# A change to a kernel

A Trainium2 kernel in Tile for eight cores. Each change is traced through the code before it is run; then its result is given, and at the end why.

## The inputs

From the reference program:

~~~python
D_MODEL = 1024
BATCH = 1
SEQ = 256
DEPTH = 2
N_MOD = 6
CONV_CH = 512
CONV_WIDTH = 31
N_HEADS = 8
HEAD_DIM = 64
ATTN_W = N_HEADS * HEAD_DIM
IDX_HEADS = 8
IDX_DIM = 32
TOPK_MAX = 256
Q_BLOCK = 128
ROPE_THETA = 10000.0
INDEX_SCALE = (IDX_DIM ** -0.5) * (IDX_HEADS ** -0.5)
N_BRANCH = 2
N_GROUPS = 4
EXPERTS_PER_GROUP = 8
N_EXPERTS = N_GROUPS * EXPERTS_PER_GROUP
TOP_K_INNER = 2
D_EXPERT = 256
EPS = 1e-6
IN_SIZES = (CONV_CH, CONV_CH, ATTN_W, HEAD_DIM, HEAD_DIM, IDX_HEADS * IDX_DIM, IDX_DIM, IDX_HEADS, N_BRANCH * D_MODEL)
N_IN = 2 * CONV_CH + ATTN_W + 2 * HEAD_DIM + IDX_HEADS * IDX_DIM + IDX_DIM + IDX_HEADS + N_BRANCH * D_MODEL
kernel_name = "hybrid_conformer_dsa_hmoe_adaln"
_drawn_inputs = setup_float32
def setup_float32(seed: int = 0) -> dict:
    key = jax.random.key(0)
    ks = jax.random.split(key, 32)
    f32 = jnp.float32
    def nrm(k, shape, scale):
        return jax.random.normal(k, shape, f32) * scale
    D = D_MODEL
    return {
        "x": nrm(ks[0], (BATCH, SEQ, D), 1.0),
        "c": nrm(ks[1], (BATCH, D), 1.0),
        "w_ada": nrm(ks[2], (DEPTH, D, N_MOD * D), 0.5 * D ** -0.5),
        "b_ada": nrm(ks[3], (DEPTH, N_MOD * D), 0.02),
        "g_norm1": 1.0 + nrm(ks[4], (DEPTH, D), 0.02),
        "w_in": nrm(ks[5], (DEPTH, D, N_IN), D ** -0.5),
        "q_norm_g": 1.0 + nrm(ks[6], (DEPTH, HEAD_DIM), 0.02),
        "k_norm_g": 1.0 + nrm(ks[7], (DEPTH, HEAD_DIM), 0.02),
        "conv_w": nrm(ks[8], (DEPTH, CONV_WIDTH, CONV_CH), CONV_WIDTH ** -0.5),
        "conv_b": nrm(ks[9], (DEPTH, CONV_CH), 0.02),
        "conv_ln_g": 1.0 + nrm(ks[10], (DEPTH, CONV_CH), 0.02),
        "conv_ln_b": nrm(ks[11], (DEPTH, CONV_CH), 0.02),
        "w_conv_out": nrm(ks[12], (DEPTH, CONV_CH, D), CONV_CH ** -0.5),
        "b_conv_out": nrm(ks[13], (DEPTH, D), 0.02),
        "w_attn_out": nrm(ks[14], (DEPTH, ATTN_W, D), ATTN_W ** -0.5),
        "w_out": nrm(ks[15], (DEPTH, D, D), D ** -0.5),
        "g_norm2": 1.0 + nrm(ks[16], (DEPTH, D), 0.02),
        "w_group": nrm(ks[17], (DEPTH, D, N_GROUPS), D ** -0.5),
        "b_group": nrm(ks[18], (DEPTH, N_GROUPS), 0.01),
        "w_router": nrm(ks[19], (DEPTH, D, N_EXPERTS), D ** -0.5),
        "b_router": nrm(ks[20], (DEPTH, N_EXPERTS), 0.01),
        "w_gate": nrm(ks[21], (DEPTH, N_EXPERTS, D, D_EXPERT), D ** -0.5),
        "w_up": nrm(ks[22], (DEPTH, N_EXPERTS, D, D_EXPERT), D ** -0.5),
        "w_down": nrm(ks[23], (DEPTH, N_EXPERTS, D_EXPERT, D), D_EXPERT ** -0.5),
    }
def setup_float32(seed=0):
    import zlib
    import numpy as np
    out = dict(_drawn_inputs(seed))
    spreads = {}
    factors = {'g_norm1': 5.105,
     'q_norm_g': 8.0,
     'k_norm_g': 8.0,
     'conv_b': 6.818,
     'conv_ln_g': 5.895,
     'conv_ln_b': 8.0,
     'b_conv_out': 8.0,
     'g_norm2': 3.167,
     'b_group': 8.0,
     'b_router': 6.659}
    for name, (base, spread) in spreads.items():
        noise = np.random.default_rng([zlib.crc32(name.encode()), seed]).standard_normal(out[name].shape)
        drawn = base * np.exp(spread * noise) if base else spread * noise
        out[name] = __import__('jax').numpy.asarray(drawn.astype(out[name].dtype))
    for name, factor in factors.items():
        out[name] = (out[name] * factor).astype(out[name].dtype)
    return out
def setup_inputs():
    return {k: jnp.asarray(v).astype(jnp.bfloat16) for k, v in setup_float32(0).items()}
~~~

## The kernel

This version passes the check below. Parts that the changes do not touch are left out, as marked.

~~~python
import numpy as np
import concourse.bass as bass
from concourse import mybir
F32 = mybir.dt.float32
BF = mybir.dt.bfloat16
F16 = mybir.dt.float16
I32 = mybir.dt.int32
AF = mybir.ActivationFunctionType
ALU = mybir.AluOpType
AX = mybir.AxisListType
G8 = [list(range(8))]
ALL = ("core_a", "core_b", "hbm")
BIG = 1e30
REPL = -3e38
EPS = 1e-6
# ... lines 16 to 30 left out
def _tables():
# ... lines 32 to 48 left out
    ident = np.eye(128, dtype=np.float32)
# ... lines 50 to 64 left out
    own = np.stack([c64, s64, c32, s32], 1).reshape(128, 4, 8, 32).transpose(2, 0, 1, 3).copy()
# ... lines 66 to 75 left out
def kernel(tc, ins, outs):
    nc = tc.nc
    V, S, PE, GP, SP = nc.vector, nc.scalar, nc.tensor, nc.gpsimd, nc.sync
# ... lines 79 to 85 left out
    with ExitStack() as es:
        cst = es.enter_context(tc.sbuf_pool(name="cst", bufs=1))
# ... lines 88 to 95 left out
            def tile(self, shape, dt, name=None, tag=None, bufs=None):
                n = int(np.prod(shape[1:])) * (4 if dt == F32 else 2)
                if tag is None or tag in self.keep or n < 128:
                    return pool_a.tile(shape, dt, name=name, tag=tag or name, bufs=bufs or 1)
                cls, nb = (("r1k", 8) if n <= 1024 else ("r2k", 5) if n <= 2048 else ("r4k", 3) if n <= 4096 else ("r8k", 2))
                return pool_a.tile(shape, dt, name=name, tag=cls, bufs=nb)
        pool_a = act
        act = Act()
        def pt(shape, dt=F32, name="pst"):
            return ps.tile(shape, dt, name=name, tag="ps")
        def warm(n):
            t = pt([128, 2, 128], name="warm")
            for _ in range(n):
                PE.matmul(t[:], lhsT=identb, rhs=identb.unsqueeze(1).broadcast_to([128, 2, 128]), start=True, stop=True)
        after = [None]
        def ld(out, in_):
            d = SP.dma_start(out=out, in_=in_)
            if after[0] is not None:
                tc.add_manual_dep(d.ins, after[0].ins.name, mybir.DependencyInfo(mybir.DependencyClass.Sync, mybir.DependencyReason.DATA), reason="load window")
            return d
        crow = cst.tile([8, 128], BF, name="crow")
        SP.dma_start(out=crow[:], in_=ins["c"][0, :].rearrange("(r p) -> r p", p=128))
        cb = cst.tile([128, cb_np.shape[1]], BF, name="cb")
        SP.dma_start(out=cb[:, 0:128], in_=cb_d[:, 0:128])
        identb = cb[:, 0:128]
        rep = cb[0:32, 128:256]
        tri = cb[:, 256:384]
        iota = cb[:, 384:448]
        w_ada = {}
        def load_ada(l, pieces=range(4)):
            if l not in w_ada:
                w_ada[l] = wp1.tile([128, 8, 768], BF, name="w_ada", tag="w_ada")
            for hh in pieces:
                ld(w_ada[l][:, 2 * hh:2 * hh + 2, :], ins["w_ada"][l, 256 * hh:256 * hh + 256, :].rearrange("(c p) n -> p c n", p=128))
        xrow = cst.tile([32, 1024], BF, name="xrow", tag="xrow")
        rows1 = cst.tile([48, 128], BF, name="rows1")
        rows2 = cst.tile([94, 128], BF, name="rows2")
        r2 = rows2[:].rearrange("r (a p) -> r a p", a=2)
        load_ada(0, [0])
        ld(xrow[:], ins["x"][0, :, :])
        ld(rows1[32:44, :], ins["b_ada"][:, :].rearrange("l (r p) -> (l r) p", p=128))
        load_ada(0, [1])
        ld(rows1[0:16, :], ins["g_norm1"][:, :].rearrange("l (r p) -> (l r) p", p=128))
        ld(rows1[16:32, :], ins["g_norm2"][:, :].rearrange("l (r p) -> (l r) p", p=128))
        load_ada(0, [2])
        ld(rows1[44:48, :].rearrange("l (a p) -> l a p", a=2)[0:2], ins["q_norm_g"][:, :].unsqueeze(1).broadcast_to([2, 2, 64]))
        ld(rows1[46:48, :].rearrange("l (a p) -> l a p", a=2), ins["k_norm_g"][:, :].unsqueeze(1).broadcast_to([2, 2, 64]))
        load_ada(0, [3])
        ld(r2[32:94], ins["conv_w"][:, :, :].rearrange("l r p -> (l r) p").unsqueeze(1).broadcast_to([62, 2, 64]))
        ld(r2[0:16], ins["conv_ln_g"][:, :].rearrange("l (r p) -> (l r) p", p=64).unsqueeze(1).broadcast_to([16, 2, 64]))
        ld(r2[16:32], ins["conv_ln_b"][:, :].rearrange("l (r p) -> (l r) p", p=64).unsqueeze(1).broadcast_to([16, 2, 64]))
        cf = cst.tile([128, cf_np.shape[1]], F32, name="cf")
        idf = cst.tile([128, 128], F32, name="idf")
        V.tensor_copy(out=idf[:], in_=identb)
        id2 = cst.tile([128, 64], BF, name="id2")
        V.tensor_tensor(out=id2[:], in0=cb[:, 0:64], in1=cb[:, 64:128], op=ALU.add)
        ident = idf[:]
        perm64, perm32 = (cf[:, 128 * i:128 * i + 128] for i in range(2))
        dup32 = [cf[0:32, 256 + 128 * i:384 + 128 * i] for i in range(2)]
        dup64 = [cf[0:64, 512 + 128 * i:640 + 128 * i] for i in range(2)]
        selj, mask2, mask4 = cf[:, 768:800], cf[:, 800:802], cf[:, 802:806]
        hj, ht = cf[32:40, 806:810], cf[32:40, 810:812]
        own = cst.tile([128, 4, 32], F32, name="own")
        onesb = cst.tile([1, 256], BF, name="onesb")
# ... lines 160 to 167 stand in the diff
        V.memset(onesh[:], 1.0)
        ones64 = cst.tile([64, 128], F32, name="ones64")
        V.memset(ones64[:], 1.0 / 64)
        epst = cst.tile([128, 1], F32, name="epst")
        V.memset(epst[:], EPS)
        eps64 = cst.tile([128, 1], F32, name="eps64")
        V.memset(eps64[:], 64 * EPS)
        mhalf = cst.tile([128, 2], F32, name="mhalf")
        V.memset(mhalf[:], -0.5)
        dume = cst.tile([1, 1], F32, name="dume")
        hhs = []
        for e in range(4):
            t = cst.tile([128, 2, 2, 64], F16, name=f"hh{e}")
            GP.memset(t[:], 0.0)
            hhs.append(t)
        W = {}
        wi = ins["w_in"]
        def kc(ap):
            return ap.rearrange("(c p) n -> p c n", p=128)
        def load_w1(l, halves=(0, 1)):
            if 0 in halves:
                W[l] = dict(qkvi=wp1.tile([128, 8, 936], BF, name="w_qkvi", tag="w_qkvi"))
            qkvi = W[l]["qkvi"]
            for hh in halves:
                ld(qkvi[:, 4 * hh:4 * hh + 4, 512:936], kc(wi[l, 512 * hh:512 * hh + 512, 1536:1960]))
        def load_q(l):
            for hh in range(2):
                ld(W[l]["qkvi"][:, 4 * hh:4 * hh + 4, 0:512], kc(wi[l, 512 * hh:512 * hh + 512, 1024:1536]))
        def load_ab(l):
            ab = wp1.tile([128, 8, 2, 64], BF, name="w_ab", tag="w_ab")
            ld(ab[:, :, 0, :], kc(wi[l, :, bass.ds(pid * 64, 64)]))
            ld(ab[:, :, 1, :], kc(wi[l, :, bass.ds(pid * 64 + 512, 64)]))
            W[l].update(ab=ab)
        def load_w2(l):
            gt = wp1.tile([128, 8, 2, 128], BF, name="w_gt", tag="w_gt")
            ld(gt[:, :, 0, :], kc(wi[l, :, bass.ds(pid * 128 + 1960, 128)]))
            ld(gt[:, :, 1, :], kc(wi[l, :, bass.ds(pid * 128 + 2984, 128)]))
            co = wp1.tile([128, 8, 128], BF, name="w_co", tag="w_co")
            for v in range(2):
                ld(co[64 * v:64 * v + 64], ins["w_conv_out"][l, :, :].rearrange("(b p) n -> p b n", p=64))
            ao = wp1.tile([128, 4, 128], BF, name="w_ao", tag="w_ao")
            ld(ao[:], kc(ins["w_attn_out"][l, :, :]))
            W[l].update(gt=gt, co=co, ao=ao)
        def load_rt(l):
            rt = wp1.tile([128, 8, 36], BF, name="w_rt", tag="w_rt")
            ld(rt[:, :, 0:4], kc(ins["w_group"][l, :, :]))
            ld(rt[:, :, 4:36], kc(ins["w_router"][l, :, :]))
            W[l].update(rt=rt)
        def load_w3(l, pieces=range(4)):
            if "wo" not in W[l]:
                W[l]["wo"] = wp1.tile([128, 8, 1024], BF, name="w_o", tag="w_o")
            wo = W[l]["wo"]
            for hh in pieces:
                ld(wo[:, 2 * hh:2 * hh + 2, :], kc(ins["w_out"][l, 256 * hh:256 * hh + 256, :]))
# ... lines 222 to 239 left out
        def xchg(out, in_, kind, pat):
            with tc.collective(replica_groups=G8, shared_outs=[out[:]], sems=1) as cc:
                (recv,) = cc.sems
                n = cc.remote_dma_broadcast_einops(out[:], in_[:], remote_sem=recv, **{kind: pat})
                return cc.wait_inc(recv, n, acquire=[out[:]])
        def rsq(dst, src, eps=epst, exp_next=False):
            y0 = act.tile(list(dst.shape), F32, name="rsy", tag="rsy")
            S.activation(y0[:], src[:], AF.Sqrt, bias=eps[:dst.shape[0]])
            if exp_next:
                S.activation(dume[:], epst[0:1], AF.Exp)
            V.reciprocal(out=dst[:], in_=y0[:])
        def split(hi, lo, src):
            V.tensor_copy(out=hi, in_=src)
            V.tensor_tensor(out=lo, in0=src, in1=hi, op=ALU.subtract)
        def transposed(rows, n, nm):
            p = pt([128, n])
            PE.matmul(p[:], lhsT=rows[:], rhs=identb[0:n, 0:n], start=True, stop=True)
            col = cst.tile([128, n], F32, name=nm)
# ... lines 258 to 263 left out
        V.scalar_tensor_tensor(out=sc[:], in0=th[:], scalar=1.0, in1=ccol, op0=ALU.add, op1=ALU.mult)
        sc2 = act.tile([128, 8], F32, name="c_s2")
        V.tensor_scalar(out=sc2[:], in0=sc[:], scalar1=0.5, scalar2=None, op0=ALU.mult)
        chl = cst.tile([128, 8, 2], F16, name="chl")
# ... lines 268 to 280 left out
        def ada_fin(l):
            pm = ada_p[l]
            mo = cst.tile([128, 6], F32, name=f"modo{l}")
            V.tensor_reduce(out=mo[:], in_=pm[:].rearrange("p m a b -> p m (a b)"), axis=AX.X, op=ALU.add)
            mo2 = cst.tile([128, 6], F32, name=f"modp{l}")
            d = V.tensor_tensor(out=mo2[:], in0=mo[:], in1=bacol[l], op=ALU.add)
            ma = cst.tile([128, 8, 6], F32, name=f"moda{l}")
# ... lines 288 to 290 left out
        def ada_use(l):
            m = moda[l]
            for i, (j, g) in enumerate(((8, g1col[l]), (32, g2col[l]))):
                A = cst.tile([128, 8], F32, name=f"A{l}{i}")
                V.scalar_tensor_tensor(out=A[:], in0=m[:, j:j + 8], scalar=1.0, in1=g, op0=ALU.add, op1=ALU.mult)
                modA[(l, i)] = A
            hg = cst.tile([128, 8], F32, name=f"hg{l}")
            V.tensor_scalar(out=hg[:], in0=m[:, 16:24], scalar1=0.5, scalar2=None, op0=ALU.mult)
            hgate[l] = hg
        cau = cst.tile([32, 256], F32, name="cau", tag="cau")
        caub = cst.tile([32, 256], BF, name="caub")
        brow = cst.tile([1, 2, 64 + 128 + 36], BF, name="brow")
        col2b = cst.tile([128, 62], BF, name="col2b")
        lnh = cst.tile([64, 32], F32, name="lnh")
        dgs = {}
        def build_dg(i, a=0, b=31):
            if a == 0:
                dgs[i] = wp1.tile([128, 31, 64], BF, name="dg", tag="dg")
            GP.tensor_tensor(out=dgs[i][:, a:b], in0=id2[:].unsqueeze(1).broadcast_to([128, b - a, 64]),
                             in1=col2b[:, 31 * i + a:31 * i + b].unsqueeze(2).broadcast_to([128, b - a, 64]), op=ALU.mult)
        def norm_stats(x):
            sq = act.tile([128, 8, 32], F32, name="sq", tag="sq")
            S.activation(sq[:], x[:], AF.Square)
            return sq
        def norm_sum(sq):
            rd = act.tile([128, 32], F32, name="rd", tag="rd")
            V.tensor_reduce(out=rd[:], in_=sq[:].rearrange("p c t -> p t c"), axis=AX.X, op=ALU.add)
# ... lines 318 to 320 left out
        def norm_scale(x, l, i):
            xA = act.tile([128, 8, 32], F32, name="xA", tag="xA")
            V.tensor_tensor(out=xA[:], in0=x[:], in1=modA[(l, i)][:].unsqueeze(2).broadcast_to([128, 8, 32]), op=ALU.mult)
            return xA
        def norm_apply(xA, rs, l, i, nm):
            t2 = act.tile([128, 8, 32], F32, name="t2", tag="t2")
            V.tensor_tensor(out=t2[:], in0=xA[:], in1=rs[:].unsqueeze(1).broadcast_to([128, 8, 32]), op=ALU.mult)
            ho = act.tile([128, 2, 8, 32], F16, name=nm, tag=nm)
            shb = moda[l][:, 24 * i:24 * i + 8].unsqueeze(2).broadcast_to([128, 8, 32])
            V.tensor_tensor(out=ho[:, 0], in0=t2[:], in1=shb, op=ALU.add)
            t3 = act.tile([128, 8, 32], F32, name="t3", tag="t3")
            V.tensor_tensor(out=t3[:], in0=t2[:], in1=shb, op=ALU.add)
            V.tensor_tensor(out=ho[:, 1], in0=t3[:], in1=ho[:, 0], op=ALU.subtract)
            return ho
        def norm_h(x, l, i, nm):
# ... lines 336 to 340 left out
            warm(14)
# ... lines 342 to 346 left out
        V.tensor_copy(out=x[:], in_=px[:])
# ... lines 348 to 351 left out
        col1 = cst.tile([128, 48], F32, name="col1")
# ... lines 353 to 362 left out
        after[0] = ada_fin(0)
        p2 = pt([128, 94])
        PE.matmul(p2[:], lhsT=rows2[:], rhs=identb[0:94, 0:94], start=True, stop=True)
        xchg(*ada_t[0], "repeat", "R p f -> S p R f")
# ... lines 367 to 372 left out
        ld(brow[:, :, 0:64], ins["conv_b"][:, :].unsqueeze(0))
        ld(brow[:, :, 64:192], ins["b_conv_out"][:, :].unsqueeze(0))
        ld(brow[:, :, 192:196], ins["b_group"][:, :].unsqueeze(0))
        ld(brow[:, :, 196:228], ins["b_router"][:, :].unsqueeze(0))
        V.tensor_scalar(out=col2b[:], in0=p2[:, 32:94], scalar1=0.5, scalar2=None, op0=ALU.mult)
        V.tensor_scalar(out=lnh[:], in0=p2[0:64, 0:32], scalar1=0.5, scalar2=None, op0=ALU.mult)
        ctq, ctk = [], []
        def build_ct(l):
            for lst, nm, j in ((ctk, "ctk", 46), (ctq, "ctq", 44)):
                ct = cst.tile([128, 2, 32], F32, name=f"{nm}{l}")
                GP.tensor_scalar(out=ct[:], in0=own[:, 0:2, :], scalar1=col1[:, j + l:j + l + 1], scalar2=None, op0=ALU.mult)
# ... lines 384 to 386 left out
        warm(17)
        S.copy(cf[:, 256:768], cfb[:, 256:768])
        S.copy(cf[:, 0:256], cfb[:, 0:256])
        S.copy(cf[:, 768:], cfb[:, 768:])
        ada_use(0)
        ho = norm_apply(norm_scale(x, 0, 0), rs0, 0, 0, "ho")
        for l in range(2):
# ... lines 394 to 398 left out
            xchg(hah, ho[:, 0], "repeat", "R p c t -> S p R c t")
            if l == 0:
                build_dg(0, 16, 31)
            KV = [(k, v) for v in range(2) for k in range(8)]
            HA = (hah, hal)
            def comb(p, shape, nm):
                t = act.tile(shape, F32, name=nm, tag=nm)
                pat = "p m v t -> p m t v" if len(shape) == 3 else "p v t -> p t v"
                V.tensor_reduce(out=t[:], in_=p[:].rearrange(pat), axis=AX.X, op=ALU.add)
# ... lines 408 to 420 left out
            V.tensor_tensor(out=ic[:], in0=ikw[0:32].unsqueeze(1).broadcast_to([32, 2, 32]), in1=own[0:32, 2:4, :], op=ALU.mult)
            kv0 = comb(pkv, [128, 32], "kv0")
            ks = act.tile([64, 32], F32, name="ks", tag="ks")
            S.activation(ks[:], kv0[0:64], AF.Square)
            kc2 = act.tile([64, 2, 32], F32, name="kc2", tag="kc2")
            V.tensor_tensor(out=kc2[:], in0=kv0[0:64].unsqueeze(1).broadcast_to([64, 2, 32]), in1=ctk[l][0:64], op=ALU.mult)
# ... lines 427 to 447 left out
            for i in range(2):
                V.tensor_tensor(out=iqc[:, i], in0=iq0[:], in1=own[:, 2 + i, :].unsqueeze(1).broadcast_to([128, 2, 32]), op=ALU.mult)
            iwm = act.tile([40, 4, 32], F32, name="iwm", tag="iwm")
            V.tensor_tensor(out=iwm[32:40], in0=ikw[32:40].unsqueeze(1).broadcast_to([8, 4, 32]), in1=hj.unsqueeze(2).broadcast_to([8, 4, 32]), op=ALU.mult)
            piqr = pt([128, 2, 32])
            for i, pm_ in enumerate((ident, perm32)):
                PE.matmul(piqr[:], lhsT=pm_, rhs=iqc[:, i], start=i == 0, stop=i == 1)
            piw = pt([128, 2])
            PE.matmul(piw[:], lhsT=iwm[32:40].rearrange("p j q -> p (j q)"), rhs=ht, start=True, stop=True)
            iqb = act.tile([128, 2, 4, 32], F32, name="iqb", tag="iqb")
            for t in range(2):
                after[0] = V.tensor_tensor(out=iqb[:, t], in0=piqr[:, t].unsqueeze(1).broadcast_to([128, 4, 32]), in1=mask4.unsqueeze(2).broadcast_to([128, 4, 32]), op=ALU.mult)
            if l == 0:
                load_q(0)
                load_w2(0)
                load_ada(1)
            else:
                load_w2(1)
                load_rt(1)
                load_w3(1, range(3))
                gcol = cst.tile([128, 1], F32, name="gcol")
                SP.dma_start(out=gcol[:], in_=moda[1][:, bass.ds(pid + 40, 1)])
            iw = act.tile([128, 2], F32, name="iw", tag="iw")
            V.tensor_copy(out=iw[:], in_=piw[:])
            selw = act.tile([128, 2, 32], F32, name="selw", tag="selw")
            for t in range(2):
                V.tensor_scalar(out=selw[:, t], in0=selj, scalar1=iw[:, t:t + 1], scalar2=None, op0=ALU.mult)
            pvo = pt([32, 64])
            PE.matmul(pvo[:], lhsT=kv0[64:128], rhs=ident[64:128, 64:128], start=True, stop=True)
            psc = psy.tile([32, 256], F32, name="psc", tag="yp1")
            PE.matmul(psc[:], lhsT=ident[0:32, 0:32], rhs=cau[:], start=True, stop=False)
            vo = act.tile([32, 64], F32, name="vo", tag="vo")
            S.copy(vo[:], pvo[:])
            vt = act.tile([128, 2, 64], F32, name="vt", tag="vt")
            with tc.collective(replica_groups=G8, shared_outs=[kia[:], hal[:], vt[:]], sems=3) as cc:
                nk = cc.remote_dma_broadcast_einops(kia[:], kvs[:], remote_sem=cc.sems[0], repeat="R p f t -> S p R f t")
                nl = cc.remote_dma_broadcast_einops(hal[:], ho[:, 1], remote_sem=cc.sems[1], repeat="R p c t -> S p R c t")
                nv = cc.remote_dma_broadcast_einops(vt[:], vo[:], remote_sem=cc.sems[2], repeat="R (p u) d -> S (R p) u d", sizes=dict(u=2))
                cc.wait_inc(cc.sems[0], nk, acquire=[kia[:]])
                cc.wait_inc(cc.sems[1], nl, acquire=[hal[:]])
                cc.wait_inc(cc.sems[2], nv, acquire=[vt[:]])
            gh = act.tile([128, 286], F16, name="gh", tag="gh")
            GP.memset(gh[:, 0:30], 0.0)
            if l == 0:
                build_ct(1)
            rel = act.tile([128, 2, 256], F32, name="rel", tag="rel")
            prl = [pt([128, 256]) for t in range(2)]
            for t in range(2):
                PE.matmul(prl[t][:], lhsT=iqb[:, t].rearrange("p j q -> p (j q)"), rhs=kia[:, :, 1, :], start=True, stop=True)
            S.activation(rel[:, 0, :], prl[0][:], AF.Relu)
            V.tensor_scalar(out=rel[:, 1, :], in0=prl[1][:], scalar1=0.0, scalar2=None, op0=ALU.max)
            for t in range(2):
                PE.matmul(psc[:], lhsT=selw[:, t], rhs=rel[:, t, :], start=False, stop=t == 1)
            ab(1)
            tb = act.tile([64, 256], F32, name="tb", tag="tb")
            S.activation(tb[:], pab[64:128, :], AF.Tanh, scale=0.5)
            glu = act.tile([64, 256], F32, name="glu", tag="glu")
# ... lines 505 to 511 stand in the diff
            def topk(it):
                m8 = act.tile([32, 8], F32, name="m8", tag="m8", bufs=2)
                src = psc if it == 0 else wk
                V.max(out=m8[:], in_=src[:])
                V.match_replace(out=wk[:], in_to_replace=m8[:], in_values=src[:], imm_value=REPL)
            pg = psy.tile([128, 2, 256], F32, name="pg", tag="yp2")
            tg = act.tile([128, 2, 256], F32, name="tg", tag="tg")
            gmm = [(g, k, v) for g in range(2) for k, v in KV]
            def gates(n):
# ... lines 521 to 529 stand in the diff
                warm(8)
            pq = psy.tile([128, 4, 2, 32], F32, name="pq", tag="yp3")
            for m in range(4):
                mm_own(pq[:, m], 128 * m, 128)
            ql = act.tile([128, 2, 4, 32], F32, name="ql", tag="ql")
            for v in range(2):
                S.copy(ql[:, v], pq[:, :, v])
            q0 = act.tile([128, 4, 32], F32, name="q0", tag="q0")
            GP.tensor_tensor(out=q0[:], in0=ql[:, 0], in1=ql[:, 1], op=ALU.add)
            qc = act.tile([128, 2, 4, 32], F32, name="qc", tag="qc")
            for i in range(2):
                GP.tensor_tensor(out=qc[:, i], in0=q0[:], in1=ctq[l][:, i].unsqueeze(1).broadcast_to([128, 4, 32]), op=ALU.mult)
            qsb = act.tile([128, 4, 2, 32], F32, name="qsb", tag="qsb")
            for e in range(2):
                S.activation(qsb[:, :, e], q0[:], AF.Square, scale=mask2[:, e:e + 1])
            maddb = act.tile([32, 256], BF, name="maddb", tag="maddb")
            V.tensor_scalar(out=maddb[:], in0=wk[:], scalar1=REPL, scalar2=-BIG, op0=ALU.not_equal, op1=ALU.mult)
# ... lines 547 to 553 stand in the diff
            conv(0, 16)
            pqr = pt([128, 4, 32])
            for i, pm_ in enumerate((ident, perm64)):
                PE.matmul(pqr[:], lhsT=pm_, rhs=qc[:, i], start=i == 0, stop=i == 1)
            pqn = pt([128, 2])
            for t in range(2):
                PE.matmul(pqn[:, t:t + 1], lhsT=qsb[:, 2 * t:2 * t + 2].rearrange("p a e q -> p (a e q)"), rhs=ones1[:], start=True, stop=True)
            qb = act.tile([128, 4, 2, 32], F32, name="qb", tag="qb")
            for e in range(2):
                S.activation(qb[:, :, e, :], pqr[:], AF.Copy, scale=mask2[:, e:e + 1])
            qn = act.tile([128, 2], F32, name="qn", tag="qn")
            S.activation(qn[:], pqn[:], AF.Identity, bias=eps64[:])
            qsc = act.tile([128, 2], F32, name="qsc", tag="qsc")
            GP.tensor_tensor(out=qsc[:], in0=qn[:], in1=mhalf[:], op=ALU.pow)
            nqsc = act.tile([128, 2], F32, name="nqsc", tag="nqsc")
            GP.tensor_scalar(out=nqsc[:], in0=qsc[:], scalar1=-1.0, scalar2=None, op0=ALU.mult)
# ... lines 570 to 582 stand in the diff
            else:
                load_w3(1, [3])
                load_e(1, 0)
            pS = [psy.tile([128, 256], F32, name=f"pS{t}", tag=f"yp{t}") for t in range(2)]
            for t in range(2):
                PE.matmul(pS[t][:], lhsT=qb[:, 2 * t:2 * t + 2].rearrange("p a e q -> p (a e q)"), rhs=kia[:, :, 0, :], start=True, stop=False)
                PE.matmul(pS[t][:], lhsT=rep, rhs=caub[:], start=False, stop=False)
# ... lines 590 to 597 stand in the diff
            for t in range(2):
                mx = act.tile([128, 1], F32, name="mx", tag="mx", bufs=2)
                V.tensor_reduce(out=mx[:], in_=pS[t][:], axis=AX.X, op=ALU.max)
                nm = act.tile([128, 1], F32, name="nmx", tag="nmx", bufs=2)
# ... lines 602 to 626 stand in the diff
                pp = pt([128, 256])
                for t in range(2):
                    PE.matmul(pp[:, 128 * t:128 * t + 128], lhsT=P[:, t, u::2], rhs=dgi[:, t, :], start=True, stop=True)
                if u == 0:
# ... lines 631 to 637 stand in the diff
            pTv = pT[:].rearrange("p u (a e q) -> p u a e q", e=2, q=32)
# ... lines 639 to 645 stand in the diff
            V.tensor_tensor(out=xn[:], in0=xg[:], in1=lnh[:, 16 + 8 * l:24 + 8 * l].unsqueeze(2).broadcast_to([64, 8, 32]), op=ALU.add)
            xt = act.tile([64, 8, 32], F32, name="xt", tag="xt")
            S.activation(xt[:], xn[:], AF.Tanh)
            cz = act.tile([64, 8, 32], F32, name="cz", tag="cz")
            V.scalar_tensor_tensor(out=cz[:], in0=xt[:], scalar=1.0, in1=xn[:], op0=ALU.add, op1=ALU.mult)
            czh = act.tile([128, 8, 32], F16, name="czh", tag="czh")
            S.copy(czh[0:64], cz[:])
            V.tensor_tensor(out=czh[64:128], in0=cz[:], in1=czh[0:64], op=ALU.subtract)
            n = cc3.remote_dma_broadcast_einops(oa[:], oh_[:], remote_sem=cc3.sems[0], repeat="R p v h q -> S p R v h q")
            n = cc3.remote_dma_broadcast_einops(cza[:], czh[:], remote_sem=cc3.sems[1], repeat="R p b t -> S p R b t")
            cc3.wait_inc(cc3.sems[0], n, acquire=[oa[:]])
            wcz = cc3.wait_inc(cc3.sems[1], n, acquire=[cza[:]])
            blk3.__exit__(None, None, None)
            after[0] = wcz
            load_g(l, l)
            S.activation(tg[:], pg[:], AF.Tanh, scale=0.5)
            dum = act.tile([1, 1], F32, name="dum", tag="dum")
            S.activation(dum[:], epst[0:1], AF.Sqrt)
            pya = pt([128, 256])
            for b in range(4):
                for v in range(2):
                    PE.matmul(pya[:], lhsT=w["ao"][:, b, :], rhs=oa[:, :, v, b, :], start=(b, v) == (0, 0), stop=(b, v) == (3, 1))
            mc = act.tile([128, 256], F32, name="mc", tag="mc")
            V.scalar_tensor_tensor(out=mc[:], in0=tg[:, 1, :], scalar=1.0, in1=pya[:], op0=ALU.add, op1=ALU.mult)
            pyc = psy.tile([128, 256], F32, name="pyc", tag="yp3")
            PE.matmul(pyc[:], lhsT=brow[:, l, 64:192], rhs=onesb[:], start=True, stop=False)
            for b in range(8):
                PE.matmul(pyc[:], lhsT=w["co"][:, b, :], rhs=cza[:, :, b, :], start=False, stop=b == 7)
            ma = act.tile([128, 256], F32, name="ma", tag="ma")
            V.scalar_tensor_tensor(out=ma[:], in0=tg[:, 0, :], scalar=1.0, in1=pyc[:], op0=ALU.add, op1=ALU.mult)
            V.tensor_tensor(out=ma[:], in0=ma[:], in1=mc[:], op=ALU.add)
            mh = act.tile([128, 8, 2, 32], F16, name="mh", tag="mh")
            mav = ma[:].rearrange("p (s t) -> p s t", t=32)
            split(mh[:, :, 0, :], mh[:, :, 1, :], mav)
            mo = act.tile([128, 8, 2, 32], F16, name="mo", tag="mo")
            warm(11)
            wmo = xchg(mo, mh, "rearrange", "R p S v t -> S p R v t")
            after[0] = wmo
            if l == 0:
                load_rt(0)
                load_u(0, 0)
                load_d(0, 0)
                load_gu(0, 1)
            else:
                load_u(1, 1)
                load_d(1, 1)
                load_gu(1, 2)
            x1 = act.tile([128, 8, 32], F32, name="x1", tag="x", bufs=2)
            for hf in range(2):
                cs = slice(4 * hf, 4 * hf + 4)
                pw = pt([128, 4, 2, 32])
                for m in range(4):
                    for k in range(8):
                        PE.matmul(pw[:, m], lhsT=w["wo"][:, k, 512 * hf + 128 * m:512 * hf + 128 * m + 128], rhs=mo[:, k], start=k == 0, stop=k == 7)
                dx = act.tile([128, 4, 32], F32, name="dx", tag="dx", bufs=2)
                V.tensor_reduce(out=dx[:], in_=pw[:].rearrange("p m v t -> p m t v"), axis=AX.X, op=ALU.add)
                V.tensor_tensor(out=dx[:], in0=dx[:], in1=hgate[l][:, cs].unsqueeze(2).broadcast_to([128, 4, 32]), op=ALU.mult)
                V.tensor_tensor(out=x1[:, cs], in0=x[:, cs], in1=dx[:], op=ALU.add)
            warm(14)
# ... lines 705 to 711 left out
            def evac_t(i, eng):
                dst = h2t[:, i // 2, 512 * (i % 2):512 * (i % 2) + 512]
                src = pht[i][:].rearrange("p c f -> p (c f)")
                if eng == "a":
                    S.copy(dst, src)
                else:
                    V.tensor_copy(out=dst, in_=src)
# ... lines 719 to 731 left out
            if l == 1:
                x1t = act.tile([32, 1024], F32, name="x1t", tag="x1t")
                x1s = cst.tile([128, 2, 128], F32, name="x1s", tag="xrow")
                px1 = [psy.tile([32, 4, 128], F32, name=f"px1{i}", tag=f"yp{2 + i}") for i in range(2)]
                for c in range(8):
                    PE.matmul(px1[c // 4][:, c % 4], lhsT=x1[:, c, :], rhs=ident, start=True, stop=True)
                pg2 = pt([128, 128])
                PE.matmul(pg2[:], lhsT=gcol[:].broadcast_to([128, 128]), rhs=ident, start=True, stop=True)
                g2s = cst.tile([128, 128], F32, name="g2s", tag="cau")
# ... lines 741 to 745 left out
            V.tensor_tensor(out=em[:], in0=pr[:, 4:36].rearrange("p (g e) -> p g e", e=8), in1=goh[:].unsqueeze(2).broadcast_to([32, 4, 8]), op=ALU.mult)
            ei = act.tile([32, 8], F32, name="ei", tag="ei")
            V.tensor_reduce(out=ei[:], in_=em[:].rearrange("p g e -> p e g"), axis=AX.X, op=ALU.add)
# ... lines 749 to 751 left out
            V.scalar_tensor_tensor(out=sel[:], in0=ei[:].unsqueeze(1).broadcast_to([32, 4, 8]), scalar=t8[:, 1:2], in1=goh[:].unsqueeze(2).broadcast_to([32, 4, 8]), op0=ALU.is_ge, op1=ALU.mult)
# ... lines 753 to 756 left out
            S.activation(ee[:], ei[:], AF.Exp, bias=nt[:, 0:1])
            ge = act.tile([32, 4], F32, name="ge", tag="ge")
            gs = act.tile([32, 1], F32, name="gs", tag="gs")
            S.activation(ge[:], pr[:, 0:4], AF.Exp, bias=nt[:, 1:2], accum_out=gs[:])
            if l == 1:
                for i in range(2):
                    S.copy(x1t[:, 512 * i:512 * i + 512], px1[i][:].rearrange("p c f -> p (c f)"))
                S.copy(g2s[:], pg2[:])
# ... lines 765 to 772 left out
            V.scalar_tensor_tensor(out=cm[:], in0=e2[:].unsqueeze(1).broadcast_to([32, 4, 8]), scalar=rden[:], in1=goh[:].unsqueeze(2).broadcast_to([32, 4, 8]), op0=ALU.mult, op1=ALU.mult)
            selp = act.tile([128, 3, 4], F16, name="selp", tag="selp")
            GP.memset(selp[:, 0], 0.0)
# ... lines 776 to 781 left out
            with tc.collective(replica_groups=G8, shared_outs=[cmt[:], selp[:]] + [t[:] for t in h2g] + ([x1s[:]] if l == 1 else ax), sems=2 + NV + 1) as cc:
                n = cc.remote_dma_broadcast_einops(h2g[0][:], h2t[:, 0], remote_sem=cc.sems[2], repeat="R (p u) f -> S (R p) u f", sizes=dict(u=2))
                n1 = cc.remote_dma_broadcast_einops(selp[:, 1:3], sel[:].rearrange("p g e -> p (g e)"), remote_sem=cc.sems[1], rearrange="R (p u) (S e) -> S (R p) u e", sizes=dict(u=2, e=4))
                for v in range(1, NV):
                    n = cc.remote_dma_broadcast_einops(h2g[v][:], h2t[:, v], remote_sem=cc.sems[2 + v], repeat="R (p u) f -> S (R p) u f", sizes=dict(u=2))
                n0 = cc.remote_dma_broadcast_einops(cmt[:], cm[:].rearrange("p g e -> p (g e)"), remote_sem=cc.sems[0], rearrange="R (p u) (S e) -> S (R p) u e", sizes=dict(u=2, e=4))
                if l == 1:
                    nx = cc.remote_dma_broadcast_einops(x1s[:], x1t[:], remote_sem=cc.sems[3], rearrange="R (p u) (S f) -> S (R p) u f", sizes=dict(u=2, f=128))
                else:
                    na = cc.remote_dma_broadcast_einops(ada_t[1][0][:], ada_t[1][1][:], remote_sem=cc.sems[4], repeat="R p f -> S p R f")
                cc.wait_inc(cc.sems[1], n1, acquire=[selp[:]])
                for v in range(NV):
                    wh2 = cc.wait_inc(cc.sems[2 + v], n, acquire=[h2g[v][:]])
                cc.wait_inc(cc.sems[0], n0, acquire=[cmt[:]])
                if l == 1:
                    cc.wait_inc(cc.sems[3], nx, acquire=[x1s[:]])
                else:
                    cc.wait_inc(cc.sems[4], na, acquire=[ada_t[1][0][:]])
# ... lines 800 to 813 left out
            warm(8 if l == 0 else 4)
            pps = pt([128, 2, 4])
            PE.matmul(pps[:], lhsT=tri, rhs=selp[:, 1:2].broadcast_to([128, 2, 4]), start=True, stop=False)
            PE.matmul(pps[:], lhsT=tri, rhs=selp[:, 2:3].broadcast_to([128, 2, 4]), start=False, stop=False)
# ... lines 818 to 822 left out
            V.scalar_tensor_tensor(out=pm[:], in0=pps[:], scalar=1.0, in1=selp[:, 1:3], op0=ALU.add, op1=ALU.mult)
            warm(4)
# ... lines 825 to 832 left out
            def onehot(pr):
                V.tensor_tensor(out=G[:, pr], in0=iota.unsqueeze(1).unsqueeze(1).broadcast_to([128, 2, 2, 64]),
                                in1=pm[:, :, 2 * pr:2 * pr + 2].unsqueeze(3).broadcast_to([128, 2, 2, 64]), op=ALU.is_equal)
            def gather(pr):
                hg = act.tile([128, NV, 8, 2, CAP], F16, name="hg", tag="hg")
                for v in range(NV):
                    for hf in range(2):
# ... lines 840 to 844 left out
                        if hf == 0:
                            S.copy(hg[:, v, 0:4], pgh[:])
# ... lines 847 to 849 left out
            def slots():
# ... lines 851 to 861 left out
                for pr in range(2):
                    S.copy(gt[:, pr].rearrange("s (q u) -> s u q", u=2) if l == 0 else gt[:, pr].rearrange("s (u q) -> s u q", u=2), pgt_[:, pr])
            def up(e, hg):
# ... lines 865 to 871 left out
                for j, (i, m, v, k) in enumerate(seq):
# ... lines 873 to 877 left out
                V.scalar_tensor_tensor(out=sg[:], in0=tgt[:], scalar=1.0, in1=pgu[:, 0], op0=ALU.add, op1=ALU.mult)
                hh = hhs[e]
                V.tensor_tensor(out=hh[:, 0, :, 0:CAP], in0=sg[:], in1=pgu[:, 1], op=ALU.mult)
                if NV == 2:
                    hd = act.tile([128, 2, CAP], F32, name="hd", tag="hd")
                    V.tensor_tensor(out=hd[:], in0=sg[:], in1=pgu[:, 1], op=ALU.mult)
                    V.tensor_tensor(out=hh[:, 1, :, 0:CAP], in0=hd[:], in1=hh[:, 0, :, 0:CAP], op=ALU.subtract)
# ... lines 885 to 893 left out
            def evac_Y(pr, Y):
                Yh = act.tile([128, NV, 1024], F16, name="Yh", tag="Yh")
                for i in range(2):
# ... lines 897 to 901 left out
                    if NV == 2:
                        V.scalar_tensor_tensor(out=Yh[:, 1, fs], in0=Y[i][:], scalar=cslot[:, pr:pr + 1], in1=Yh[:, 0, fs], op0=ALU.mult, op1=ALU.subtract)
# ... lines 904 to 913 left out
            def gated(i, c0, n, dst, src, eng):
                if eng == "v":
                    V.tensor_tensor(out=dst, in0=src, in1=g2c[:, 2 * i + c0:2 * i + c0 + n].unsqueeze(1).unsqueeze(3).broadcast_to([128, 8, n, 32]), op=ALU.mult)
                else:
                    for c in range(n):
                        S.activation(dst[:, :, c], src[:, :, c], AF.Copy, scale=g2c[:, 2 * i + c:2 * i + c + 1])
            def dt(shape, i=0):
                return pt(shape) if l == 0 else psy.tile(shape, F32, name="dt", tag=f"yp{2 + i}")
            def dense():
                buf = wp1.tile([128, NV, 10, 256], F16, name="hT", tag="w_o")
                hT, hid = buf[:, :, 0:8], buf[:, :, 8:10]
                for v in range(NV):
                    for c in range(8):
# ... lines 927 to 929 left out
                        S.copy(hT[:, v, c], ptr[:].rearrange("p u q -> p (u q)"))
                pyd = py if l == 1 else [psy.tile([128, 2, 256], F32, name="pyd", tag=f"yp{i}") for i in range(4)]
                for e in range(4):
                    pcb = dt([128, 2, 128])
                    for u in range(2):
                        for v in range(2):
                            PE.matmul(pcb[:, u], lhsT=cmh[:, u, v, e:e + 1].broadcast_to([128, 128]), rhs=identb, start=v == 0, stop=v == 1)
# ... lines 937 to 946 left out
                    V.scalar_tensor_tensor(out=tgd[:], in0=tgd[:], scalar=1.0, in1=pd[0][:], op0=ALU.add, op1=ALU.mult)
                    V.tensor_tensor(out=tgd[:], in0=tgd[:], in1=pd[1][:], op=ALU.mult)
                    V.tensor_tensor(out=tgd[:], in0=tgd[:], in1=cbs[:].unsqueeze(1).broadcast_to([128, 2, 256]), op=ALU.mult)
                    V.tensor_copy(out=hid[:, 0], in_=tgd[:])
                    if NV == 2:
                        V.tensor_tensor(out=hid[:, 1], in0=tgd[:], in1=hid[:, 0], op=ALU.subtract)
# ... lines 953 to 990 left out
                py.append(psy.tile([128, 2, 256], F32, name="py", tag=f"yp{i}") if i < 2 else pt([128, 2, 256]))
# ... lines 992 to 999 left out
            if l == 1:
# ... lines 1001 to 1006 left out
                col = tc.collective(replica_groups=G8, shared_outs=so, sems=2 + 2 * l)
# ... lines 1008 to 1018 left out
            for i in range(4):
                scatter(1, Yh, py, i, (1,) if l == 0 else None) if l == 1 or i > 1 else None
                if l == 1:
                    dst = yo[:, i // 2, 4 * (i % 2):4 * (i % 2) + 4, :]
                    src = py[i][:].rearrange("p c (a t) -> p (c a) t", a=2)
                    if i % 2 == 0:
                        V.tensor_copy(out=dst, in_=src)
                    else:
                        S.copy(dst, src)
                    continue
                dst = yo[:, i // 2, :, 2 * (i % 2):2 * (i % 2) + 2, :]
                src = py[i][:].rearrange("p c (s t) -> p s c t", t=32)
                gated(i, 0, 2, dst, src, "v" if i % 2 == 0 else "a")
# ... lines 1032 to 1039 left out
            col = tc.collective(replica_groups=G8, shared_outs=so, sems=2 + 2 * l)
# ... lines 1041 to 1048 left out
            S.activation(dume[:], epst[0:1], AF.Sqrt)
            warm(12)
            ada_use(1)
            with blk as cc:
                for i in range(2):
                    n = cc.remote_dma_broadcast_einops(yi[:, i], yo[:, i], remote_sem=cc.sems[i], rearrange="R p S c t -> S p R c t")
                for i in range(2):
                    wyi = cc.wait_inc(cc.sems[i], n, acquire=[yi[:, i]])
            after[0] = wyi
            x = act.tile([128, 8, 32], F32, name="x2", tag="x", bufs=2)
            for i in range(2):
                ys = act.tile([128, 4, 32], F32, name="ys", tag="ys")
                V.tensor_reduce(out=ys[:].rearrange("p c t -> p (c t)"), in_=yi[:, i].rearrange("p r c t -> p (c t) r"), axis=AX.X, op=ALU.add)
                V.tensor_tensor(out=x[:, 4 * i:4 * i + 4], in0=x1[:, 4 * i:4 * i + 4], in1=ys[:], op=ALU.add)
        xo = act.tile([128, 2, 128], BF, name="xo")
        with blk as cc:
            for u in range(2):
                n = cc.remote_dma_broadcast_einops(yi[:, u], yo[:, u], remote_sem=cc.sems[u], rearrange="R p S f -> S p R f")
            for u in range(2):
                cc.wait_inc(cc.sems[u], n, acquire=[yi[:, u]])
# ... lines 1069 to 1073 left out
                V.tensor_tensor(out=xo[:, u], in0=t[:], in1=x1s[:, u], op=ALU.add)
                n2 = cc.remote_dma_broadcast_einops(xa[:, u], xo[:, u], remote_sem=cc.sems[2 + u], repeat="R p f -> S p R f")
            for u in range(2):
                cc.wait_inc(cc.sems[2 + u], n2, acquire=[xa[:, u]])
        for u in range(2):
            SP.dma_start(out=outs[0][0, :, :].rearrange("(p u) f -> u p f", u=2)[u], in_=xa[:, u].rearrange("p r f -> p (r f)"))
~~~

## The check

Each version is built for the chip and then run in the instruction-level simulator with its race detector on. The run must end, and the outputs must be finite and agree with the reference within bounds. A version can fail by a data race, a semaphore race, a deadlock, NaN or inf, wrong values, a read of memory that it has not written, or a refusal by the build. The simulator fills memory that was never written with NaN and refuses most reads of bytes that still belong to an earlier tile. Tile gives a tile its slot at its first write; tiles of one tag take their slots in the order in which the code first writes them, while other ready work may be reordered; a deadlock over slots is found when the kernel is built.

## Change 1, to the kernel above

~~~diff
--- before.py
+++ after.py
@@ -160,8 +160,13 @@
         V.memset(onesb[:], 1.0)
         onesD = cst.tile([128, 128], F32, name="onesD")
         V.memset(onesD[:], 1.0 / 1024)
-        onesC = cst.tile([64, 64], F32, name="onesC")
-        V.memset(onesC[:], 1.0 / 512)
+        eps0 = cst.tile([32, 2], F32, name="eps0")
+        V.memset(eps0[:], 0.0)
+        V.memset(eps0[:, 1:2], EPS)
+        onesS = cst.tile([128, 2], F32, name="onesS")
+        V.memset(onesS[:], 0.0)
+        V.memset(onesS[0:64, 0:1], 1.0 / 512)
+        V.memset(onesS[64:128, 1:2], 1.0 / 512)
         ones1 = cst.tile([128, 1], F32, name="ones1")
         V.memset(ones1[:], 1.0)
         onesh = cst.tile([128, 1], F16, name="onesh")
@@ -505,7 +510,6 @@
             def do_glu():
                 V.scalar_tensor_tensor(out=glu[:], in0=tb[:], scalar=1.0, in1=pab[0:64, :], op0=ALU.add, op1=ALU.mult)
                 S.copy(gh[0:64, 30:286], glu[:])
-                GP.tensor_tensor(out=gh[64:128, 30:286], in0=glu[:], in1=gh[0:64, 30:286], op=ALU.subtract)
             if l == 0:
                 GP.tensor_copy(out=caub[:], in_=cau[:])
             wk = act.tile([32, 256], F32, name="wk", tag="wk")
@@ -521,9 +525,11 @@
                 for _ in range(n):
                     g, k, v = gmm.pop(0)
                     PE.matmul(pg[:, g, :], lhsT=w["gt"][:, k, g, :], rhs=HA[v][:, :, k, :], start=(k, v) == (0, 0), stop=(k, v) == (7, 1))
-            for it in range(3):
+            for it in range(2):
                 topk(it)
             do_glu()
+            topk(2)
+            V.tensor_tensor(out=gh[64:128, 30:286], in0=glu[:], in1=gh[0:64, 30:286], op=ALU.subtract)
             for it in range(3, 8):
                 topk(it)
             if l == 0:
@@ -547,7 +553,7 @@
             pc = pt([64, 256])
             PE.matmul(pc[:], lhsT=brow[:, l, 0:64], rhs=onesb[:], start=True, stop=False)
             if l == 1:
-                warm(14)
+                warm(6)
             def conv(a, b):
                 for i in range(a, b):
                     PE.matmul(pc[:], lhsT=dgs[l][:, i, :], rhs=gh[:, i:i + 256], start=False, stop=i == 30)
@@ -570,13 +576,14 @@
             conv(16, 31)
             cy = act.tile([64, 256], F32, name="cy", tag="cy")
             S.copy(cy[:], pc[:])
-            ca = act.tile([64, 8, 32], F32, name="ca", tag="ca")
+            cas = act.tile([128, 8, 32], F32, name="cas", tag="cas")
+            ca = cas[0:64]
             cza = pool_a.tile([128, 8, 8, 32], F16, name="cza", tag="r8k", bufs=2)
             oa = act.tile([128, 8, 2, 4, 32], F16, name="oa", tag="oa")
-            blk3 = tc.collective(replica_groups=G8, shared_outs=[ca[:], oa[:], cza[:]], sems=3)
+            blk3 = tc.collective(replica_groups=G8, shared_outs=[ca, oa[:], cza[:]], sems=3)
             cc3 = blk3.__enter__()
-            n = cc3.remote_dma_broadcast_einops(ca[:], cy[:], remote_sem=cc3.sems[2], rearrange="R p (S t) -> S p R t")
-            wca = cc3.wait_inc(cc3.sems[2], n, acquire=[ca[:]])
+            n = cc3.remote_dma_broadcast_einops(ca, cy[:], remote_sem=cc3.sems[2], rearrange="R p (S t) -> S p R t")
+            wca = cc3.wait_inc(cc3.sems[2], n, acquire=[ca])
             after[0] = wca
             if l == 0:
                 load_w3(0)
@@ -590,8 +597,7 @@
             for t in range(2):
                 PE.matmul(pS[t][:], lhsT=rep, rhs=maddb[:], start=False, stop=True)
             gates(2)
-            sx = act.tile([64, 8, 32], F32, name="sx", tag="sx")
-            S.activation(sx[:], ca[:], AF.Square)
+            S.activation(cas[64:128], ca, AF.Square)
             P = act.tile([128, 2, 256], F32, name="P", tag="P")
             sm = act.tile([128, 2], F32, name="sm", tag="sm")
             dgi = act.tile([128, 2, 128], F32, name="dgi", tag="dgi")
@@ -602,25 +608,24 @@
                 V.tensor_tensor(out=nm[:], in0=mx[:], in1=nqsc[:, t:t + 1], op=ALU.mult)
                 S.activation(P[:, t, :], pS[t][:], AF.Exp, bias=nm[:], scale=qsc[:, t:t + 1], accum_out=sm[:, t:t + 1])
             pst = pt([32, 2])
-            for i, src in enumerate((ca, sx)):
-                for r in range(8):
-                    PE.matmul(pst[:, i:i + 1], lhsT=src[:, r, :], rhs=onesC[:, 0:1], start=r == 0, stop=r == 7)
+            for r in range(8):
+                PE.matmul(pst[:], lhsT=cas[:, r, :], rhs=onesS[:], start=r == 0, stop=r == 7)
             mus = act.tile([32, 2], F32, name="mus", tag="mus")
             mu2 = act.tile([32, 1], F32, name="mu2", tag="mu2")
-            S.activation(mu2[:], pst[:, 0:1], AF.Square)
-            S.activation(mus[:, 1:2], pst[:, 1:2], AF.Identity, bias=epst[0:32])
-            S.copy(mus[:, 0:1], pst[:, 0:1])
-            GP.tensor_tensor(out=mus[:, 1:2], in0=mus[:, 1:2], in1=mu2[:], op=ALU.subtract)
-            GP.tensor_tensor(out=mus[:, 1:2], in0=mus[:, 1:2], in1=mhalf[0:32, 0:1], op=ALU.pow)
+            V.tensor_tensor(out=mus[:], in0=pst[:], in1=eps0[:], op=ALU.add)
+            GP.tensor_tensor(out=mu2[:], in0=mus[:, 0:1], in1=mus[:, 0:1], op=ALU.mult)
+            GP.tensor_tensor(out=mu2[:], in0=mus[:, 1:2], in1=mu2[:], op=ALU.subtract)
+            GP.tensor_tensor(out=mus[:, 1:2], in0=mu2[:], in1=mhalf[0:32, 0:1], op=ALU.pow)
             pbc = [pt([64, 32]) for _ in range(2)]
-            gates(10)
-            PE.matmul(pbc[0][:], lhsT=mus[:, 0:1].broadcast_to([32, 64]), rhs=ident[0:32, 0:32], start=True, stop=True)
+            gates(4)
+            for i in range(2):
+                PE.matmul(pbc[i][:], lhsT=mus[:, i:i + 1].broadcast_to([32, 64]), rhs=ident[0:32, 0:32], start=True, stop=True)
             for t in range(2):
                 ri = act.tile([128, 1], F32, name="ri", tag="ri", bufs=2)
                 V.reciprocal(out=ri[:], in_=sm[:, t:t + 1])
                 V.tensor_scalar(out=dgi[:, t, :], in0=ident, scalar1=ri[:], scalar2=None, op0=ALU.mult)
             xc = act.tile([64, 8, 32], F32, name="xc", tag="xc")
-            V.tensor_tensor(out=xc[:], in0=ca[:], in1=pbc[0][:].unsqueeze(1).broadcast_to([64, 8, 32]), op=ALU.subtract)
+            V.tensor_tensor(out=xc[:], in0=ca, in1=pbc[0][:].unsqueeze(1).broadcast_to([64, 8, 32]), op=ALU.subtract)
             V.tensor_tensor(out=xc[:], in0=xc[:], in1=lnh[:, 8 * l:8 * l + 8].unsqueeze(2).broadcast_to([64, 8, 32]), op=ALU.mult)
             pT = act.tile([128, 2, 256], F32, name="pT", tag="pT")
             for u in range(2):
@@ -631,7 +636,6 @@
                     V.tensor_copy(out=pT[:, u, :], in_=pp[:])
                 else:
                     S.copy(pT[:, u, :], pp[:])
-            PE.matmul(pbc[1][:], lhsT=mus[:, 1:2].broadcast_to([32, 64]), rhs=ident[0:32, 0:32], start=True, stop=True)
             xg = act.tile([64, 8, 32], F32, name="xg", tag="xg")
             V.tensor_tensor(out=xg[:], in0=xc[:], in1=pbc[1][:].unsqueeze(1).broadcast_to([64, 8, 32]), op=ALU.mult)
             po = pt([128, 4, 32])
@@ -639,7 +643,7 @@
             for e in range(2):
                 for u in range(2):
                     PE.matmul(po[64 * e:64 * e + 64], lhsT=vt[:, u, :], rhs=pTv[:, u, :, e, :], start=u == 0, stop=u == 1)
-            gates(20)
+            gates(len(gmm))
             oh_ = act.tile([128, 2, 4, 32], F16, name="oh_", tag="oh_")
             split(oh_[:, 0], oh_[:, 1], po[:])
             xn = act.tile([64, 8, 32], F32, name="xn", tag="xn")
~~~

### Trace

1. The hunks in order.
 - Constants: `onesC` [64,64] goes; `eps0` [32,2] and `onesS` [128,2] arrive, all F32 in `cst`.
 - `do_glu`: the GP subtract into `gh[64:128, 30:286]` is removed.
 - Top-k: iterations 0 and 1, then `do_glu`, then `topk(2)`, then the subtract on V, then 3 to 7.
 - `warm(14)` becomes `warm(6)` in layer 1.
 - `ca` becomes the lower half of `cas` [128,8,32]; `blk3` gets `ca` as an AP.
 - `sx` goes; the square lands in `cas[64:128]`.
 - The 16 `pst` matmuls become 8, and the mean and variance chain moves to V and GP.
 - `gates(10)` becomes `gates(4)`, both `pbc` matmuls are together, and `gates(20)` becomes `gates(len(gmm))`.

2. Constants. `eps0` is zeroed whole, then column 1 becomes EPS. `onesS` is zeroed whole, then [0:64, 0] and [64:128, 1] become 1/512. All of these are V memsets on SBUF, starting at partitions 0 or 64. Every byte is written before the first layer reads it. Space per partition falls: 256 bytes go, 16 arrive before padding. The printed readers of `onesC` were the two `pst` matmuls' loop, now gone; left-out lines cannot be checked.

3. `gh`: who writes each part before `conv` reads `gh[:, i:i + 256]`? Columns 0:30 of all 128 partitions come from `GP.memset(gh[:, 0:30], 0.0)`. Rows 0:64 of 30:286 come from `S.copy(gh[0:64, 30:286], glu[:])`. Rows 64:128 come from the new V subtract. Trip i=0 reads 0:256, i=15 reads 15:271, i=30 reads 30:286, the exact width. The subtract stands before `conv(0, 16)` in the code, so Tile sees write before read and orders PE behind V.

4. Is the V subtract legal and ordered? `in0=glu[:]` and `in1=gh[0:64, 30:286]` both start at partition 0, hence the same quadrant, so the Vector hang case that the Trainium skill gives under "VectorE: DVE Perf Modes" does not arise. The output starts at 64, as `czh[64:128]` already does from inputs at 0. `gh[0:64]` is written by S, so V needs a semaphore from S; Tile generates it from the read-after-write. `topk(2)` sits between to cover the latency and touches only `m8` and `wk`.

5. Does the split of the top-k loop lose or repeat an iteration? Calls are 0, 1, 2, then 3 to 7: eight in all, 8x8 = 64 values as before. Only it=0 reads `psc`; later trips read `wk`. `m8` has two buffers and each is consumed by the following `match_replace` on the same engine. `do_glu` reads `tb` and `pab`, both issued by `ab(1)` and the Tanh before; it has one PSUM input. No cycle appears.

6. `cas` storage. 8x32x4 = 1024 bytes, so `Act.tile` gives class `r1k`, the class `ca` and `sx` had (if, as its use suggests, the tag is not in the unseen `keep`). The tile count in that class falls by one. From here the class sees `cas`, `dgi`, `xc`, `xg`, `oh_`, `xn`, `xt`, `cz`, `czh`: nine against eight slots. The ninth, `czh`, needs an earlier one back: `cas` is last read by `xc`, and `dgi` by the `pp` matmuls, both before `czh` in the code. Neither release depends on `czh`, so no slot cycle.

7. The half-tile collective. `remote_dma_broadcast_einops(ca, cy[:], ...)` writes [64,8,32] from [64,(8 32)], the same pattern and shape. Remote writers touch partitions 0:64; the local Square touches 64:128. Could the Square run before the data lands? It reads `ca`, and `wait_inc(cc3.sems[2], n, acquire=[ca])` precedes it. Partial APs already serve as destination and acquire, as in `xa[:, u]`. In `shared_outs` the printed lists pass whole tiles; no printed line refuses a slice, and the slice names all bytes peers write. That remains a residual risk. Semaphore indices and count 3 are unchanged; `n` from this broadcast is used at once.

8. Is `S.activation(cas[64:128], ca, AF.Square)` legal? It takes 64 lanes from start 0 to start 64. The Tanh of `pab[64:128, :]` into `tb` at 0 already shifts halves on this engine. Input and output do not overlap.

9. `pst`. lhsT is `cas[:, r, :]` [128,32], rhs `onesS` [128,2], out [32,2], K=128. r=0 starts, r=7 stops. Column 0 sums 8x64 = 512 channels over 512, the mean; column 1 does the same for the squares. Zero weights meet only finite data, since both halves are written. A single group now owns the bank, where previously two successive groups shared it.

10. Statistics. `mus = pst + eps0` gives the mean and E[x²]+EPS; V has one PSUM input. GP then works only on SBUF, as it must: mu2 = mean², mu2 = mus1 - mu2, `mus[:, 1:2]` = mu2^-0.5. This equals the former formula. Do GP steps see each other's results? All lie in partitions 0:32, so each core reads what it wrote itself, and Tile tracks the dependencies besides. The in-place subtract has equal input and output addresses.

11. `pbc`. lhsT `mus[:, i:i + 1].broadcast_to([32, 64])`, each into its own PSUM tile. `pbc[1]` is now first written before the two `pp` tiles instead of after. Could that close a slot cycle in tag `ps`, whose buffer count is not printed? `pbc[0]` is released by `xc`, which needs no `pp`. `pbc[1]` is released by `xg`, which reads `xc` and `pbc[1]` only. `pp` for u=0 can be copied out by V before `xg`, and u=1 by S. `po` needs `pT` afterwards. If u=1 waited for the slot of `pbc[1]`, `xg` on V does not wait for u=1. No cycle.

12. Gates. `gmm` holds 2x16 = 32 entries. Calls: 2, 4, then `len(gmm)` evaluated as 26; total 32. Formerly 2+10+20 = 32. After six pops, g=0 stands at k=6, v=0; its stop comes at the sixteenth, and g=1's start, which clears the shared bank's bits, comes only after g=0 is complete. `tg` reads `pg` afterwards.

13. Remaining. `warm(6)` writes a throwaway tile in another bank than the open `pc` group. The later uses of `ca` (Square and `xc`) take an AP without `[:]` consistently, and `sx` has no printed reader left.

14. Weighing. No definite fault emerged. The riskiest new access is the remote write into half a tile beside a local write to the other half; `acquire=[ca]` and the Square's own read of `ca` close the order, leaving only the builder's acceptance of a slice in `shared_outs`. The forecast is a pass.

Verdict before the run: it passes the check (chance of passing: 85 in 100).

### Result

The version passed the check.

## Why change 1 passed

A near version was refused by the build:

~~~text
AssertionError: tensor_scalar on nc.gpsimd: op0=add and op1=pow must each be one of bypass, add, subtract, mult, max, min, is_equal, is_gt, is_ge, is_le, is_lt, the Pool engine's TENSOR_SCALAR op set (neuron-cc: NCC_IXCG966 "Instruction engine check failed (Pool)"; a bit-vector op pair is a Vector-engine-only form there, NCC_IBIR766). not_equal and the bit-vector ops run on nc.vector.tensor_scalar; divide, pow, mod and abs_max on neither engine's tensor_scalar
~~~

From that version to this one:

~~~diff
--- before.py
+++ after.py
@@ -161,4 +161,7 @@
         onesD = cst.tile([128, 128], F32, name="onesD")
         V.memset(onesD[:], 1.0 / 1024)
+        eps0 = cst.tile([32, 2], F32, name="eps0")
+        V.memset(eps0[:], 0.0)
+        V.memset(eps0[:, 1:2], EPS)
         onesS = cst.tile([128, 2], F32, name="onesS")
         V.memset(onesS[:], 0.0)
@@ -610,8 +613,8 @@
             mus = act.tile([32, 2], F32, name="mus", tag="mus")
             mu2 = act.tile([32, 1], F32, name="mu2", tag="mu2")
-            V.tensor_copy(out=mus[:], in_=pst[:])
+            V.tensor_tensor(out=mus[:], in0=pst[:], in1=eps0[:], op=ALU.add)
             GP.tensor_tensor(out=mu2[:], in0=mus[:, 0:1], in1=mus[:, 0:1], op=ALU.mult)
             GP.tensor_tensor(out=mu2[:], in0=mus[:, 1:2], in1=mu2[:], op=ALU.subtract)
-            GP.tensor_scalar(out=mus[:, 1:2], in0=mu2[:], scalar1=EPS, scalar2=-0.5, op0=ALU.add, op1=ALU.pow)
+            GP.tensor_tensor(out=mus[:, 1:2], in0=mu2[:], in1=mhalf[0:32, 0:1], op=ALU.pow)
             pbc = [pt([64, 32]) for _ in range(2)]
             gates(4)
~~~

The change folds the mean and mean-square sums into one matmul group and moves the ScalarE steps of the variance chain to V and GP. The place where it breaks most easily is the epsilon and the power of -0.5.

The near version copied `pst` into `mus` and then ran `GP.tensor_scalar(... scalar1=EPS, scalar2=-0.5, op0=ALU.add, op1=ALU.pow)`. The build refused it: `pow` is not in the Pool engine's TENSOR_SCALAR op set, and the message adds that it runs on neither engine's tensor_scalar. The rule comes from the message.

Here `V.tensor_tensor(out=mus[:], in0=pst[:], in1=eps0[:], op=ALU.add)` adds EPS to column 1 only while it evacuates PSUM, and `GP.tensor_tensor(out=mus[:, 1:2], in0=mu2[:], in1=mhalf[0:32, 0:1], op=ALU.pow)` takes the power with a tensor operand. The kernel before the change already used that tensor_tensor form for `mus`, and still does for `qsc`.

The values stay right because `V.memset(onesS[:], 0.0)` followed by 1/512 in opposite halves separates the two sums. The Square fills `cas[64:128]` before the matmuls read it, and `acquire=[ca]` makes the Square wait for the peers' data.

On a chip. No chip run of this version is shown, and a pass in the simulator leaves that open.

The trace in hindsight. The forecast was right. Step 10 covers the deciding line: it checks the values and the memory of the `pow` chain, but not whether Pool accepts `pow` in the instruction form used; the near version fell on that question with another form. Steps 7 and 9 close the data order and the sums.

Step 6 is false: "nine against eight slots" omits tiles. `cy` (256x4 = 1024 bytes), `qb` (4x2x32x4 = 1024) and `maddb` (512) also fall in `r1k` if their tags are outside `keep`. In the code `cy` is the source of the broadcast that writes `cas`, and `qb` and `maddb` are read by the `pS` matmuls after it, so `czh` need not be the first tile that waits for a slot. `P`, at 2048, does not.

Step 6 rested on the unseen `keep`; step 11 did not have the `ps` buffer count.

The result settles the doubt of step 7: the builder accepts the slice `ca` in `shared_outs`.

To carry over. When arithmetic moves to the Pool engine or is fused into a two-op instruction, check each op against that instruction form's permitted set, since `pow` was accepted in tensor_tensor and refused in tensor_scalar.
